# A change to a kernel

A Trainium2 kernel in raw Bass. Each change is traced through the code before it is run; then its result is given, and at the end why.

## The inputs

From the reference program:

~~~python
D_MODEL = 1024
BATCH = 1
SEQ = 2048
DEPTH = 1
CHUNK = 64
SSD_EXPAND = 2
SSD_INNER = SSD_EXPAND * D_MODEL
SSD_HEADDIM = 64
SSD_HEADS = SSD_INNER // SSD_HEADDIM
SSD_GROUPS = 4
SSD_STATE = 128
SSD_CONV = 4
SSD_CONV_DIM = SSD_INNER + 2 * SSD_GROUPS * SSD_STATE
DT_MIN = 0.001
DT_MAX = 0.1
SC_WIDTH = D_MODEL
SC_CONV = 3
N_BRANCHES = 2
_S0 = SSD_INNER
_S1 = _S0 + SSD_CONV_DIM
_S2 = _S1 + SSD_HEADS
_S3 = _S2 + SC_WIDTH
_S4 = _S3 + SC_WIDTH
_S5 = _S4 + SC_WIDTH
IN_DIM = _S5 + N_BRANCHES * D_MODEL
IN_SPLITS = (_S0, _S1, _S2, _S3, _S4, _S5)
N_EXPERTS = 32
TOP_K = 4
EXPERT_FF = D_MODEL
SWIGLU_LIMIT = 7.0
SWIGLU_ALPHA = 1.702
DN_ALPHA = (2.0 * DEPTH) ** 0.25
DN_BETA = (8.0 * DEPTH) ** -0.25
LN_EPS = 1e-5
RMS_EPS = 1e-5
N_ADA = 6
kernel_name = 'hybrid_ssd_shortconv_moe_deepnorm'
_drawn_inputs = setup_inputs
def setup_inputs(seed: int = 0) -> dict:
    key = jax.random.key(seed)
    ks = jax.random.split(key, 26)
    L, D = DEPTH, D_MODEL
    def nrm(k, shape, scale):
        return jax.random.normal(k, shape, jnp.float32) * scale
    dt0 = jnp.exp(jax.random.uniform(ks[7], (L, SSD_HEADS), jnp.float32,
                                     minval=math.log(DT_MIN), maxval=math.log(DT_MAX)))
    return {
        'x': nrm(ks[0], (BATCH, SEQ, D), 1.0),
        'c': nrm(ks[1], (BATCH, D), 1.0),
        'w_ada': nrm(ks[2], (L, D, N_ADA * D), D ** -0.5),
        'b_ada': nrm(ks[3], (L, N_ADA * D), 0.02),
        'w_in': nrm(ks[4], (L, D, IN_DIM), D ** -0.5),
        'conv_ssd_w': nrm(ks[5], (L, SSD_CONV, SSD_CONV_DIM), SSD_CONV ** -0.5),
        'conv_ssd_b': nrm(ks[6], (L, SSD_CONV_DIM), 0.02),
        'dt_bias': dt0 + jnp.log(-jnp.expm1(-dt0)),
        'a_log': jnp.log(jax.random.uniform(ks[8], (L, SSD_HEADS), jnp.float32, minval=1.0, maxval=16.0)),
        'd_skip': 1.0 + nrm(ks[9], (L, SSD_HEADS), 0.02),
        'ssd_norm_w': 1.0 + nrm(ks[10], (L, SSD_INNER), 0.02),
        'w_ssd_out': nrm(ks[11], (L, SSD_INNER, D), DN_BETA * SSD_INNER ** -0.5),
        'conv_short_w': nrm(ks[12], (L, SC_CONV, SC_WIDTH), SC_CONV ** -0.5),
        'w_short_out': nrm(ks[13], (L, SC_WIDTH, D), DN_BETA * SC_WIDTH ** -0.5),
        'b_gate': nrm(ks[14], (L, N_BRANCHES * D), 0.02),
        'w_o': nrm(ks[15], (L, D, D), DN_BETA * D ** -0.5),
        'ln1_g': 1.0 + nrm(ks[16], (L, D), 0.02),
        'ln1_b': nrm(ks[17], (L, D), 0.02),
        'w_router': nrm(ks[18], (L, D, N_EXPERTS), D ** -0.5),
        'b_router': nrm(ks[19], (L, N_EXPERTS), 0.01),
        'w_gu': nrm(ks[20], (L, N_EXPERTS, D, 2 * EXPERT_FF), D ** -0.5),
        'b_gu': nrm(ks[21], (L, N_EXPERTS, 2 * EXPERT_FF), 0.02),
        'w_down': nrm(ks[22], (L, N_EXPERTS, EXPERT_FF, D), DN_BETA * EXPERT_FF ** -0.5),
        'b_down': nrm(ks[23], (L, N_EXPERTS, D), 0.02),
        'ln2_g': 1.0 + nrm(ks[24], (L, D), 0.02),
        'ln2_b': nrm(ks[25], (L, D), 0.02),
    }
def setup_inputs(seed=0):
    import zlib
    import numpy as np
    out = dict(_drawn_inputs(seed))
    spreads = {}
    factors = {'conv_ssd_b': 8.0,
     'd_skip': 25.625,
     'ssd_norm_w': 24.592,
     'b_gate': 8.0,
     'b_router': 4.356,
     'b_gu': 8.0,
     'b_down': 8.0,
     'ln2_g': 8.285,
     'ln2_b': 8.033}
    for name, (base, spread) in spreads.items():
        noise = np.random.default_rng([zlib.crc32(name.encode()), seed]).standard_normal(out[name].shape)
        drawn = base * np.exp(spread * noise) if base else spread * noise
        out[name] = __import__('jax').numpy.asarray(drawn.astype(out[name].dtype))
    for name, factor in factors.items():
        out[name] = (out[name] * factor).astype(out[name].dtype)
    return out
~~~

## The kernel

This version passes the check below. Parts that the changes do not touch are left out, as marked.

~~~python
import math
from contextlib import ExitStack
import concourse.bass as bass
from concourse import mybir
F32 = mybir.dt.float32
F32R = mybir.dt.float32r
I32 = mybir.dt.int32
U32 = mybir.dt.uint32
ALU = mybir.AluOpType
ACT = mybir.ActivationFunctionType
AX = mybir.AxisListType
P = 128
D = 1024
SEQ = 2048
KD = D // P
TT = SEQ // P
INNER = 2 * D
HEADS = 32
HD = 64
GROUPS = 4
HG = HEADS // GROUPS
NSTATE = 128
CONV = 4
# ... lines 24 to 32 left out
BANK = 512
N_Z = INNER // P
N_XBC = (INNER + 2 * GROUPS * NSTATE) // P
# ... lines 36 to 39 left out
ROW_XBC = 0
ROW_Z = ROW_XBC + N_XBC
ROW_Q = ROW_Z + N_Z
ROW_GATE = ROW_Q + N_SC
# ... lines 44 to 48 left out
SH1, SC1 = 0, KD
# ... lines 50 to 53 left out
def wait(eng, sem, value):
    if isinstance(value, int) and value <= 0:
        return
    eng.wait_ge(sem, value)
def apart(eng, S):
    eng.sem_inc(S.passed, 1)
# ... lines 60 to 81 left out
class Chain:
    def __init__(self, eng, sem):
        self.eng, self.sem, self.n, self.k = eng, sem, 0, 0
# ... lines 85 to 92 left out
def stack(ctx, nc, phase):
    def sb(name, shape, dt=F32):
        return ctx.enter_context(nc.sbuf_tensor(f"{phase}_{name}", shape, dt))
    def ps(name, shape, dt=F32):
        return ctx.enter_context(nc.psum_tensor(f"{phase}_ps_{name}", shape, dt))
    return sb, ps
def product(pe, out, lhs, rhs, steps):
    parts = ((0, 0), (0, 1), (1, 0))
    for k in range(steps):
        for n, (a, b) in enumerate(parts):
            last = pe.matmul(out, lhs[a](k), rhs[b](k), start=(k == 0 and n == 0), stop=(k == steps - 1 and n == 2))
    return last
# ... lines 105 to 140 stand in the diff
            b = (g - 1) * self.GROUP + j
            apart(pool, S)
            pool.dma_start(S.ada_d[0:1, b * BANK:(b + 1) * BANK], self.strip(self.bias[g - 1], j)).then_inc(self.row_out, 16)
# ... lines 144 to 153 stand in the diff
        sb, ps = stack(ctx, nc, "nin")
        R = 4
# ... lines 156 to 164 stand in the diff
        st = [sb(f"st{i}", [P, 2, 6]) for i in range(R)]
        mv = [sb(f"mv{i}", [P, 2]) for i in range(R)]
# ... lines 167 to 176 stand in the diff
                                      "bias_zero", "plus_one", "dt_rounded", "dt_split"))
        bgu_in, bgu_plus, bgu_out = sem("nin_bgu_in"), sem("nin_bgu_plus"), sem("nin_bgu_out")
# ... lines 179 to 213 stand in the diff
                pool.memset(S.eps[:], EPS).then_inc(consts, 1)
                pool.wait_ge(consts, 2)
                pool.affine_select(out=S.tri[:], in_=S.ones[:], pattern=[[1, P]], compare_op=ALU.is_ge, fill=0.0,
                                   base=0, channel_multiplier=-1).then_inc(consts, 1)
# ... lines 218 to 229 stand in the diff
                pool.dma_start(S.b_gu_d[:, 0:FF], A["b_gu"][:, 0:FF]).then_inc(bgu_out, 16)
# ... lines 231 to 235 left out
                pool.wait_ge(bias_in, 16 * GROUP * (NG - 1))
                for g in range(1, NG):
                    for j in range(GROUP):
                        if ((g - 1) * GROUP + j) * BANK // D == ADA_SC2:
                            one = S.ones[j * STRIP:j * STRIP + 1, 0:1].to_broadcast([1, BANK])
                            pool.tensor_tensor(M.strip(M.bias[g - 1], j), M.strip(M.bias[g - 1], j), one, ALU.add).then_inc(plus_one, 1)
                M.store(pool, S, 1)
                pool.wait_ge(plus_one, 2)
# ... lines 244 to 270 stand in the diff
                last.then_inc(turned, 1)
# ... lines 272 to 285 stand in the diff
                def root(t):
# ... lines 287 to 306 stand in the diff
                for t in range(TT + 2):
# ... lines 308 to 310 left out
                        act.wait_ge(table, 2)
# ... lines 312 to 321 stand in the diff
            def _(dve):
                def statistics(t):
                    s = t % R
                    dve.wait_ge(x_in[s], 16 * (t // R + 1))
                    for half in range(2):
                        dve.bn_stats(st[s][:, half, :], xt[s][:, half * BANK:(half + 1) * BANK]).then_inc(halves, 1)
# ... lines 328 to 337 left out
                def low(t):
                    dve.wait_ge(rounded, t + 1)
                    cols = slice(t * P, (t + 1) * P)
                    dve.tensor_tensor(h_lo[:, :, cols], ht[t % 2][:], h_hi[:, :, cols].bitcast(F32),
                                      ALU.subtract).then_inc(split, 1)
                columns = psC.rearrange("p m j -> p j m")
                half = GROUP // 2
                def by_block(t):
# ... lines 346 to 353 stand in the diff
                shift, scale = slice(SH1, SH1 + KD), slice(SC1, SC1 + KD)
                dve.tensor_tensor(by_block(S.modT[:, shift]), columns[:, 0:half, :], by_block(b_col[:, shift]), ALU.add).then_inc(table, 1)
                dve.tensor_tensor(by_block(b_col[:, scale]), columns[:, half:GROUP, :], by_block(b_col[:, scale]), ALU.add).then_inc(biased, 1)
                dve.wait_ge(biased, 1)
                dve.tensor_scalar(S.modT[:, scale], b_col[:, scale], 1.0, None, ALU.add).then_inc(table, 1)
                for t in range(TT + 3):
# ... lines 360 to 364 left out
                        low(t - 3)
# ... lines 366 to 373 stand in the diff
    with ExitStack() as ctx:
        sb, ps = stack(ctx, nc, "dec")
        W = TT * HEADS
        bias, alog, loads = S.dt_bias, S.dt_alog, S.dt_in
# ... lines 378 to 380 left out
        e = sb("e", [P, W])
        u = sb("u", [P, W])
        um = sb("um", [P, W])
        zero = sb("zero", [P, W])
# ... lines 385 to 393 stand in the diff
            sem("dec_stored"), sem("dec_tail"))
        heads_done, heads_kept = M.heads_done, M.heads_kept
        def per_tile(t):
            return t[:].rearrange("p (t h) -> p t h", h=HEADS)
# ... lines 398 to 408 stand in the diff
            @block.tensor
            def _(pe):
                steps_of(pe, M, h_hi, h_lo, slice(SEQ - P, SEQ)).then_inc(heads_done, 1)
                for t in range(TT):
# ... lines 413 to 447 stand in the diff
                chain.step(dve.scalar_tensor_tensor(out=av[:], in0=v[:], scalar=-1.0, in1=v[:], op0=ALU.mult, op1=ALU.max))
# ... lines 449 to 460 left out
                dve.scalar_tensor_tensor(out=per_tile(la), in0=per_tile(S.dt), scalar=-1.0,
                                         in1=a[:].unsqueeze(1).to_broadcast([P, TT, HEADS]), op0=ALU.mult,
                                         op1=ALU.mult).then_inc(la_ready, 1)
                dve.wait_ge(sums, 1)
                dve.tensor_copy(S.acum[:], psA[:]).then_inc(la_ready, 1)
# ... lines 466 to 484 stand in the diff
            sp.dma_start(w[:], A["w_in_t"][bass.ds(n * P, P), :].rearrange("p (k m) -> p k m", k=KD)).then_inc(w_in, 16)
        def round_w(act, n, s):
            act.wait_ge(w_in, 16 * n + 16)
            wait(act, done, n - 1)
            act.copy(w_hi[s][:], w[:]).then_inc(w_rounded, 1)
        def split_w(dve, n, s):
            dve.wait_ge(w_rounded, n + 1)
# ... lines 492 to 497 stand in the diff
        sb, ps = stack(ctx, nc, "prj")
        TB = SEQ // BANK
        ob = [sb(f"out{i}", [P, SEQ]) for i in range(2)]
        c_sb = sb("c", [P, SEQ])
        cx = sb("cx", [P, SEQ])
# ... lines 503 to 509 stand in the diff
        zero = sb("zero", [P, D])
# ... lines 511 to 515 left out
        def kinds(eng, xbc, z, short):
# ... lines 517 to 524 left out
            with eng.Fori(0, N_SC // 2) as r:
                for s in range(2):
                    for part in range(2):
                        short(C0 + r * 4 + s * 2 + part, r * 2 + s, s, part)
# ... lines 529 to 539 stand in the diff
                    sp.dma_start(S.parts_d[i * HEADS:(i + 1) * HEADS, :], part).then_inc(parts_out, 16)
                def load(q, s):
                    if not (isinstance(q, int) and 2 * q + s < 2):
                        load_w(sp, 2 * q + s)
                pipeline(sp, N_WHOLE, 2, [(0, load)])
                load_w(sp, N_WHOLE)
            @block.tensor
# ... lines 547 to 552 stand in the diff
                        last = product(pe, psP[s][:, b * BANK:(b + 1) * BANK],
                                       [lambda k, x=x: x[:, k, :] for x in (w_hi[s], w_lo[s])],
                                       [lambda k, x=x: x[:, k, b * BANK:(b + 1) * BANK] for x in (h_hi, h_lo)], KD)
                    last.then_inc(done, 1)
                pipeline(pe, N_WHOLE, 2, [(0, tile)])
# ... lines 558 to 564 stand in the diff
                    wait(act, stored[s], 8 * (ROW_XBC + i - s))
                    act.activation(ob[s][:], psP[s][:], ACT.Identity, bias=cb[:, bass.ds(i, 1)],
                                   scale=cw[:, bass.ds(i * CONV + CONV - 1, 1)]).then_inc(act_part, 1)
                    act.wait_ge(drained, n + 1)
                    act.activation(ob[s][:], ob[s][:], ACT.Silu).then_inc(act_out, 1)
                def z(n, i, s):
                    ahead(n, s)
                    act.wait_ge(stored[s], 8 * (ROW_Z + i - s))
                    act.activation(ob[s][:], psP[s][:], ACT.Silu).then_inc(act_out, 1)
                def short(n, i, s, part):
                    ahead(n, part)
# ... lines 576 to 582 stand in the diff
                act.copy(middle.bitcast(F32R), sums).then_inc(sums_high, 1)
                act.wait_ge(parts_out, 48)
                act.wait_ge(params, 64)
                kinds(act, xbc, z, short)
            @block.vector
# ... lines 588 to 594 stand in the diff
                    chain.item(i, CONV - 2)
                    for shift in range(1, CONV):
                        ins = dve.scalar_tensor_tensor(out=ob[s][:, shift:], in0=psP[s][:, :SEQ - shift],
# ... lines 598 to 609 left out
                def short(n, i, s, part):
                    ahead(n, part)
                    first = N_XBC * (CONV - 2)
# ... lines 613 to 616 left out
                    if part == 1:
                        dve.wait_ge(done, n + 1)
                        dve.tensor_tensor(cx[:], psP[part][:], c_sb[:], ALU.mult).then_inc(drained, 1)
# ... lines 620 to 624 left out
                        for shift in range(1, SCONV):
                            chain.step(dve.scalar_tensor_tensor(out=ob[s][:, shift:], in0=cx[:, :SEQ - shift],
# ... lines 627 to 633 stand in the diff
                dve.wait_ge(sums_high, 2)
                dve.wait_ge(sums_rest, 1)
                dve.tensor_tensor(low, sums, middle, ALU.subtract).then_inc(sums_rest, 1)
# ... lines 637 to 657 left out
def scan_tiles(nc, A, S, sem, sems, h_hi, h_lo, w_hi, w_lo, gb, w_split, done, load_w, round_w, split_w):
    with ExitStack() as ctx:
        sb, ps = stack(ctx, nc, "ssd")
        GT = HG * HD // P
# ... lines 662 to 664 left out
        STEPS = 3 * KD
        PER = BANKS * STEPS // UNITS
        HALF = PER // 2
        NOUT = 3
        HH = HG // 2
        PARTS = 3 * HEADS
# ... lines 671 to 688 left out
        psP = ps("p", [P, 2, BANK])
        psA = ps("acum", [P, HG, P])
# ... lines 691 to 707 left out
        def heads(t, u):
# ... lines 709 to 716 left out
        def bank_rows(B):
            n = B // TB
            row = ROW_Q + n // 3 if is_q(B) else ROW_GATE + n // 3 * 2 + n % 3
# ... lines 720 to 724 left out
        with nc.Block() as block:
            @block.sync
            def _(sp):
                def load_x(u):
                    g, c = place(u)
                    s, cols = u % 2, slice(c * P, (c + 1) * P)
                    wait(sp, turned, u - 1)
                    wait(sp, cs_ready, later(u - 2) if u > 1 else 0)
                    wait(sp, xs_ready, u - 1)
                    apart(sp, S)
                    for dst, row in ((bT[s], ROW_XBC + N_Z + g), (cT[s], ROW_XBC + N_Z + GROUPS + g)):
                        sp.dma_start(dst[:], S.rows_d[row * P:(row + 1) * P, cols]).then_inc(xb_in[s], 16)
                    row = ROW_XBC + g * GT
                    sp.dma_start(xT[s][:], S.rows_d[row * P:(row + GT) * P, cols].rearrange("(a p) t -> p a t", p=P)).then_inc(xb_in[s], 16)
# ... lines 739 to 743 left out
                def load_z(u):
# ... lines 745 to 747 left out
                    row = ROW_Z + g * GT
# ... lines 749 to 772 left out
            def _(pe):
                def bank_step(i):
                    B, k, part = i // STEPS, i % STEPS // 3, i % 3
# ... lines 776 to 807 left out
                def back(u):
# ... lines 809 to 815 left out
                    for h in range(HG):
                        rows, cols = slice(h % 2 * HD, (h % 2 + 1) * HD), slice(h // 2 * P, (h // 2 + 1) * P)
# ... lines 818 to 907 left out
            def _(dve):
                def spread_sums(u, half):
# ... lines 910 to 912 left out
                    first = g * HG + half * HH
# ... lines 914 to 991 left out
def branches(nc, A, S, sem, sems):
    with ExitStack() as ctx:
        sb, ps = stack(ctx, nc, "brn")
        KY, KQ = INNER // P, KD
        ITEMS = KY + KQ
        NU = D // P
        TB = SEQ // BANK
        NRAW, NSQ = 8, 4
# ... lines 1000 to 1006 left out
        HALF = ITEMS // 2
        w = [sb(f"w{c}", [P, HALF, P]) for c in range(2)]
        w_hi = [sb(f"w_hi{i}", [P, ITEMS, P], F32R) for i in range(2)]
        w_lo = [sb(f"w_lo{i}", [P, ITEMS, P], F32R) for i in range(2)]
# ... lines 1011 to 1014 left out
        psA = [ps(f"a{i}", [P, BANK]) for i in range(2)]
        psB = [ps(f"b{i}", [P, BANK]) for i in range(2)]
        psQ = ps("squares", [P, BANK])
        raw_in, w_in, gates_in = sems("brn_raw", NRAW), sems("brn_w", 2), sems("brn_gates", 2)
# ... lines 1019 to 1034 left out
                def load_w(u, n, s, tb):
                    for c in range(2):
                        wait(sp, w_split, 2 * u - 1 + c)
                        apart(sp, S)
                        sp.dma_start(w[c][:], A["w_branch_t"][bass.ds(n * P, P), c * HALF * P:(c + 1) * HALF * P]
                                     .rearrange("p (k m) -> p k m", k=HALF)).then_inc(w_in[c], 16)
# ... lines 1041 to 1045 left out
                def load(u, n, s, tb):
                    load_w(u, n, s, tb)
                    load_gates(u, n, s, tb)
# ... lines 1049 to 1100 left out
                def round_w(u, n, s):
                    wait(act, unit_done, u - 1)
                    for c in range(2):
                        act.wait_ge(w_in[c], 16 * u + 16)
                        act.copy(w_hi[s][:, c * HALF:(c + 1) * HALF, :], w[c][:]).then_inc(w_rounded, 1)
# ... lines 1106 to 1135 left out
                def split_w(u, n, s):
                    for c in range(2):
                        part = slice(c * HALF, (c + 1) * HALF)
                        dve.wait_ge(w_rounded, 2 * u + c + 1)
                        dve.tensor_tensor(w_lo[s][:, part, :], w[c][:], w_hi[s][:, part, :].bitcast(F32), ALU.subtract).then_inc(w_split, 1)
# ... lines 1141 to 1218 left out
        sb, ps = stack(ctx, nc, "mix")
# ... lines 1220 to 1231 left out
        R = 4
        def ring(name, shape, dt=F32):
            return [sb(f"{name}{i}", shape, dt) for i in range(R)]
        xt, r, x1, xn = ring("x", [P, D]), ring("r", [P, D]), ring("x1", [P, D]), ring("xn", [P, D])
# ... lines 1236 to 1239 left out
        psT = ps("t", [P, KD, P])
        psL = ps("logits", [P, BANK])
        par_in, wo_rounded, wo_split = (sem(f"mix_{n}") for n in ("params", "wo_rounded", "wo_split"))
# ... lines 1243 to 1260 left out
                def load_x(t):
                    wait(sp, summed, t - R + 1)
                    apart(sp, S)
                    sp.dma_start(xt[t % R][:], A["x"][t * P:(t + 1) * P, :]).then_inc(x_in[t % R], 16)
# ... lines 1265 to 1457 left out
def route(nc, A, S, sem, sems):
    with ExitStack() as ctx:
        sb, ps = stack(ctx, nc, "rt")
        E = EXPERTS
# ... lines 1462 to 1496 left out
        psR = ps("rank", [P, TT * E])
        psC = ps("count", [P, TT * E])
        psK = ps("tokens", [P, BANK])
        psE = ps("experts", [P, BANK])
# ... lines 1501 to 1620 left out
def experts(nc, A, S, sem, sems):
    with ExitStack() as ctx:
        sb, ps = stack(ctx, nc, "moe")
        F2 = 2 * FF
        KF = FF // P
        NB = 4
        U = 2048
# ... lines 1628 to 1633 left out
        w_hi, w_lo = ([sb(f"{n}{i}", [P, U], F32R) for i in range(NB)] for n in ("w_hi", "w_lo"))
# ... lines 1635 to 1641 left out
        psD = ps("down", [P, D])
        psT = ps("t", [P, KD, P])
# ... lines 1644 to 1891 left out
def combine(nc, A, S, sem, sems, out):
    with ExitStack() as ctx:
        sb, ps = stack(ctx, nc, "fin")
        R = 6
        Y = 4
        B = 4
# ... lines 1898 to 1911 left out
        psT = sums[0:E3, 2 * D:2 * D + SEQ]
# ... lines 1913 to 1918 left out
        with nc.Block() as block:
# ... lines 1920 to 1941 left out
            def _(pe):
# ... lines 1943 to 1947 left out
                for t in range(TT):
# ... lines 1949 to 1952 left out
                    for c in range(D // BANK):
                        cols = slice(c * BANK, (c + 1) * BANK)
                        pe.matmul(psB[t % B][:, cols], alpha[:], S.rows_of(t)[:, cols], start=True, stop=False)
                    pe.wait_ge(gated, t + 1)
                    for c in range(D // BANK):
                        cols = slice(c * BANK, (c + 1) * BANK)
# ... lines 1959 to 1963 left out
                    for c in range(D // BANK):
                        cols = slice(c * BANK, (c + 1) * BANK)
# ... lines 1966 to 1992 left out
            def _(dve):
# ... lines 1994 to 2016 left out
                dve.tensor_scalar(alpha[:], S.ident[:], DN_ALPHA, None, ALU.mult).then_inc(alpha_ready, 1)
# ... lines 2018 to 2022 left out
                dve.tensor_tensor(d_part[low, :], psT[low, :], d_high[low, :].bitcast(F32), ALU.subtract).then_inc(dense_ready, 1)
                dve.wait_ge(bdn_high, 1)
                dve.wait_ge(bdn_gated, 1)
                dve.tensor_tensor(b_part[mid, :], b_dn[mid, :], b_high[mid, :].bitcast(F32), ALU.subtract).then_inc(bdn_ready, 1)
# ... lines 2027 to 2031 left out
def build(nc, A, out):
    with ExitStack() as top:
        in_use = []
        def sem(name):
            in_use.append(nc.alloc_semaphore(name=name))
            return in_use[-1]
# ... lines 2038 to 2041 left out
        def sems(name, n):
            return [sem(f"{name}{i}") for i in range(n)]
        def dram(name, shape, dt=F32):
            return nc.dram_tensor(name, shape, dt).ap()
        S = Shared()
        S.passed = nc.alloc_semaphore(name="passed")
        S.ada_d = dram("ada_scratch", (1, 4 * D))
        S.rows_d = dram("rows_scratch", (N_ROWS * P, SEQ))
        S.acum_d = dram("acum_scratch", (HEADS, SEQ))
        S.parts_d = dram("parts_scratch", (3 * HEADS, SEQ))
        S.y_d = dram("y_scratch", (INNER, SEQ))
        S.mixin_d = dram("mixin_scratch", (D, SEQ))
        S.x1_d = dram("x1_scratch", (SEQ, D))
        S.h2_d = dram("h2_scratch", (SEQ, D))
        S.b_gu_d = dram("b_gu_scratch", (EXPERTS, 2 * FF))
        S.sum_d = dram("sum_scratch", (SEQ + P, D))
        sb, _ = stack(top, nc, "keep")
        S.ident = sb("ident", [P, P])
        S.tri = sb("tri", [P, P])
        S.ones = sb("ones", [P, P])
        S.eps = sb("eps", [P, 1])
        with ExitStack() as ctx:
            sb, _ = stack(ctx, nc, "table")
            S.modT = sb("modT", [P, 2 * KD])
            S.silu_c = sb("silu_c", [P, KD])
# ... lines 2067 to 2069 left out
            S.chunk_decay = sb("chunk_decay", [P, TT * HEADS])
            with ExitStack() as hctx:
                sb, _ = stack(hctx, nc, "h")
# ... lines 2073 to 2087 stand in the diff
        S.logits = sb("logits", [P, TT * EXPERTS])
        S.dense = S.logits
        S.slot_token = sb("slot_token", [P, MOE_COLS], I32)
        S.slot_home = sb("slot_home", [P, MOE_COLS], I32)
        S.slot_prob = sb("slot_prob", [P, MOE_COLS])
        S.expert = sb("expert", [P, MOE_COLS], I32)
        S.fresh = sb("fresh", [P, MOE_COLS], I32)
        S.tiles = sb("tiles", [P, 3], I32)
        with ExitStack() as mctx:
            sb, _ = stack(mctx, nc, "mix")
            S.wo, S.m = [sb(f"wo{i}", [P, D]) for i in range(4)], [sb(f"m{i}", [P, KD, P]) for i in range(2)]
            S.ta, S.mixin_out = [sb(f"out{i}", [P, BANK]) for i in range(2)], sems("brn_stored", 2)
            S.wo_in, S.m_in = sems("mix_wo", 4), sems("mix_in", 2)
            branches(nc, A, S, sem, sems)
            mix_out(nc, A, S, sem, sems)
        sb, _ = stack(top, nc, "keep")
        S.w_gu = [sb(f"w_gu{c}", [P, D * 2 * FF // GU_ROWS]) for c in range(GU_ROWS // P)]
        S.gu_in, S.x1_in = sems("gu_in", len(S.w_gu)), sems("x1_in", len(S.w_gu))
        S.rows_of = lambda t: S.w_gu[t // 4][:, t % 4 * D:(t % 4 + 1) * D]
        route(nc, A, S, sem, sems)
        experts(nc, A, S, sem, sems)
        combine(nc, A, S, sem, sems, out)
        in_use.append(S.passed)
        release_semaphores()
def layouts(i):
# ... lines 2113 to 2116 left out
    w_in = i["w_in"][0]
# ... lines 2118 to 2136 left out
        "w_in_t": col_tiles(w_main),
# ... lines 2138 to 2162 left out
    arrays, A = {}, {}
# ... lines 2164 to 2166 left out
        A[name] = nc.dram_tensor(f"in_{name}", a.shape, mybir.dt.from_np(a.dtype), kind="ExternalInput").ap()
# ... lines 2168 to 2171 left out
~~~

## The check

Each version is built for the chip and then run in the instruction-level simulator with its race detector on. The run must end, and the outputs must be finite and agree with the reference within bounds. A version can fail by a data race, a semaphore race, a deadlock, NaN or inf, wrong values, a read of memory that it has not written, or a refusal by the build. The simulator fills memory that was never written with NaN and refuses most reads of bytes that still belong to an earlier tile.

## Change 1, to the kernel above

~~~diff
--- before.py
+++ after.py
@@ -105,36 +105,23 @@
 class Rows:
     GROUP = 4
     W = GROUP * BANK
+    HALF = W // 2
     STRIP = P // GROUP
-    def __init__(self, ctx, nc, sem, sems):
+    PARTS = 2 * KD
+    def __init__(self, ctx, nc, sem):
         sb, ps = stack(ctx, nc, "mod")
-        self.wa = [sb(f"w{i}", [P, self.W]) for i in range(3)]
         self.bias = [sb(f"bias{g}", [P, BANK]) for g in range(2)]
         self.heads = sb("heads", [HEADS, SEQ])
         self.dt_hi, self.dt_lo = (sb(f"dt_{n}", [P, KD, HEADS], F32R) for n in ("hi", "lo"))
-        self.psR = [ps(f"row{i}", [P, BANK]) for i in range(2)]
-        self.psH = [ps(f"heads{i}", [P, BANK]) for i in range(2)]
-        self.w_in = sems("mod_w", len(self.wa))
+        self.psR = ps("row", [P, BANK])
+        self.psH = ps("heads", [P, BANK])
         self.chunk_done, self.row_added, self.row_out, self.heads_done, self.heads_kept = (
             sem(f"mod_{n}") for n in ("chunk", "row_added", "row_out", "heads_done", "heads_kept"))
     def strip(self, t, j):
         return t[j * self.STRIP:j * self.STRIP + 1, :]
-    def load(self, sp, S, A, i):
-        g, k = i // KD, i % KD
-        wait(sp, self.chunk_done, i - len(self.wa) + 1)
-        apart(sp, S)
-        sp.dma_start(self.wa[i % len(self.wa)][:],
-                     A["w_ada"][k * P:(k + 1) * P, g * self.W:(g + 1) * self.W]).then_inc(self.w_in[i % len(self.wa)], 16)
-    def chunk(self, pe, S, i):
-        g, k = i // KD, i % KD
-        pe.wait_ge(self.w_in[i % len(self.wa)], 16 * (i // len(self.wa) + 1))
-        for j in range(self.GROUP):
-            last = pe.matmul(self.strip(self.psR[g % 2], j), S.silu_c[:, k:k + 1],
-                             self.wa[i % len(self.wa)][:, j * BANK:(j + 1) * BANK], start=k == 0, stop=k == KD - 1)
-        last.then_inc(self.chunk_done, 1)
     def add(self, dve, g):
-        dve.wait_ge(self.chunk_done, (g + 1) * KD)
-        dve.tensor_tensor(self.bias[g - 1][:], self.psR[g % 2][:], self.bias[g - 1][:], ALU.add).then_inc(self.row_added, 1)
+        dve.wait_ge(self.chunk_done, (g + 1) * self.PARTS)
+        dve.tensor_tensor(self.bias[g - 1][:], self.psR[:], self.bias[g - 1][:], ALU.add).then_inc(self.row_added, 1)
     def store(self, pool, S, g):
         pool.wait_ge(self.row_added, g)
         for j in range(self.GROUP):
@@ -144,10 +131,16 @@
         pool.wait_ge(self.row_out, 16 * self.GROUP * g)
 def steps_of(pe, M, h_hi, h_lo, cols, ks=range(KD)):
     b = cols.start // BANK
-    out = M.psH[b % 2][0:HEADS, cols.start - b * BANK:cols.stop - b * BANK]
+    out = M.psH[0:HEADS, cols.start - b * BANK:cols.stop - b * BANK]
     for k in ks:
         for n, (w, h) in enumerate(((M.dt_hi, h_hi), (M.dt_hi, h_lo), (M.dt_lo, h_hi))):
             last = pe.matmul(out, w[:, k, :], h[:, k, cols], start=(k == 0 and n == 0), stop=(k == KD - 1 and n == 2))
+    return last
+def project_bank(pe, S, w_hi, w_lo, h_hi, h_lo, b, ks=range(KD)):
+    cols = slice(b * BANK, (b + 1) * BANK)
+    for k in ks:
+        for n, (w, h) in enumerate(((w_hi, h_hi), (w_hi, h_lo), (w_lo, h_hi))):
+            last = pe.matmul(S.psP0[:, cols], w[:, k, :], h[:, k, cols], start=(k == 0 and n == 0), stop=(k == KD - 1 and n == 2))
     return last
 def front(nc, A, S, sem, sems, M, h_hi, h_lo):
     with ExitStack() as ctx:
@@ -156,9 +149,12 @@
         GROUP = 4
         W = GROUP * BANK
         NG = 6 * D // W
-        NWA = len(M.wa)
+        NWA = 4
         STRIP = P // GROUP
+        PARTS = M.PARTS
         assert W == 2 * D and NG == 3
+        wa = [sb(f"w{i}", [P, M.HALF]) for i in range(NWA)]
+        w_in = sems("nin_w", NWA)
         cT = sb("cT", [P, KD])
         b_col = sb("b_col", [P, 2 * KD])
         xt = [sb(f"x{i}", [P, D]) for i in range(R)]
@@ -167,10 +163,11 @@
         sd = [sb(f"sd{i}", [P, 1]) for i in range(R)]
         rs = [sb(f"rs{i}", [P, 1]) for i in range(R)]
         ht = [sb(f"h{i}", [P, KD, P]) for i in range(2)]
-        kept = sb("kept", [P, BANK])
+        kept = M.bias[1]
         b_up = M.heads[:, FF:2 * FF]
-        psT = [ps(f"t{i}", [P, KD, P]) for i in range(2)]
-        psC = M.psH[1][:, 0:BANK // P * GROUP].rearrange("p (m j) -> p m j", j=GROUP)
+        KH = KD // 2
+        psT = [ps(f"t{i}", [P, KH, P]) for i in range(2)]
+        psC = S.psP0[:, 3 * BANK:3 * BANK + BANK // P * GROUP].rearrange("p (m j) -> p m j", j=GROUP)
         x_in = sems("nin_x", R)
         small_in, col_in, consts, silu_done, first_kept, turned, biased, table, bias_in, bias_zero, plus_one, dt_rounded, dt_split = (
             sem(f"nin_{n}") for n in ("small", "col", "consts", "silu", "first_kept", "turned", "biased", "table", "bias",
@@ -179,35 +176,38 @@
         halves, stats, sqrt_done, inverse, normed, transposed, modulated, rounded, split = (
             sem(f"nin_{n}") for n in ("halves", "stats", "sqrt", "inverse", "normed", "transposed", "modulated", "rounded", "split"))
         def chunks_with(t):
-            return [KD + i for i in range(KD) if i * 3 // 2 == t]
+            return range(PARTS + 2 * t, PARTS + 2 * t + 2)
         with nc.Block() as block:
             @block.sync
             def _(sp):
                 def load_w(i):
-                    M.load(sp, S, A, i)
+                    g, k, half = i // PARTS, i // 2 % KD, i % 2
+                    wait(sp, M.chunk_done, i - NWA + 1)
+                    apart(sp, S)
+                    first = g * W + half * M.HALF
+                    sp.dma_start(wa[i % NWA][:], A["w_ada"][k * P:(k + 1) * P, first:first + M.HALF]).then_inc(w_in[i % NWA], 16)
                 def load_x(t):
-                    wait(sp, transposed, t - R + 1)
+                    wait(sp, transposed, 2 * (t - R + 1))
                     apart(sp, S)
                     sp.dma_start(xt[t % R][:], A["x"][t * P:(t + 1) * P, :]).then_inc(x_in[t % R], 16)
                 sp.dma_start(cT[:], A["cT"]).then_inc(small_in, 16)
-                for i in range(KD):
+                for i in range(PARTS):
                     load_w(i)
                     if i == NWA - 1:
                         sp.dma_start(b_col[:], A["b_adaT"]).then_inc(col_in, 16)
-                    if i == KD - 2:
+                    if i == PARTS - 3:
                         load_x(0)
                 for t in range(1, R):
                     load_x(t)
                 sp.dma_start(S.dt_w, A["w_dt"].rearrange("p (k n) -> p k n", k=KD)).then_inc(S.dt_in, 16)
                 sp.dma_start(S.dt_bias, A["dt_bias"][0].partition_broadcast(P)).then_inc(S.dt_in, 16)
                 sp.dma_start(S.dt_alog, A["a_log"][0].partition_broadcast(P)).then_inc(S.dt_in, 16)
+                sp.dma_start(S.prj_w[:], A["w_in_t"][0:P, :].rearrange("p (k m) -> p k m", k=KD)).then_inc(S.prj_in, 16)
                 for t in range(TT):
+                    if t + R < TT:
+                        load_x(t + R)
                     for i in chunks_with(t):
                         load_w(i)
-                    if t + R < TT:
-                        load_x(t + R)
-                for i in range(2 * KD, 2 * KD + NWA):
-                    load_w(i)
             @block.gpsimd
             def _(pool):
                 pool.memset(S.ones[:], 1.0).then_inc(consts, 1)
@@ -218,12 +218,14 @@
                 pool.affine_select(out=S.ident[:], in_=S.ones[:], pattern=[[1, P]], compare_op=ALU.is_equal, fill=0.0,
                                    base=0, channel_multiplier=-1).then_inc(consts, 1)
                 pool.memset(kept[:], 0.0).then_inc(consts, 1)
-                for part in M.bias:
-                    pool.memset(part[:], 0.0).then_inc(bias_zero, 1)
-                pool.wait_ge(bias_zero, 2)
-                pool.wait_ge(M.chunk_done, KD)
+                pool.memset(M.bias[0][:], 0.0).then_inc(bias_zero, 1)
+                pool.wait_ge(bias_zero, 1)
+                pool.wait_ge(M.chunk_done, PARTS)
                 pool.dma_start(b_up, A["b_gu"][:, FF:2 * FF]).then_inc(bgu_in, 16)
                 for g in range(1, NG):
+                    if g == 2:
+                        pool.wait_ge(turned, 1)
+                        apart(pool, S)
                     for j in range(GROUP):
                         b = g * GROUP + j
                         pool.dma_start(M.strip(M.bias[g - 1], j), A["b_ada"][0:1, b * BANK:(b + 1) * BANK]).then_inc(bias_in, 16)
@@ -244,27 +246,41 @@
                 pool.wait_ge(bgu_out, 32)
             @block.tensor
             def _(pe):
+                def chunk(i):
+                    g, k, half = i // PARTS, i // 2 % KD, i % 2
+                    pe.wait_ge(w_in[i % NWA], 16 * (i // NWA + 1))
+                    if i == PARTS:
+                        pe.wait_ge(first_kept, 1)
+                    if i == 2 * PARTS:
+                        pe.wait_ge(M.row_added, 1)
+                    for j in range(2):
+                        last = pe.matmul(M.strip(M.psR, 2 * half + j), S.silu_c[:, k:k + 1], wa[i % NWA][:, j * BANK:(j + 1) * BANK],
+                                         start=k == 0, stop=k == KD - 1)
+                    last.then_inc(M.chunk_done, 1)
                 def turn(t):
                     pe.wait_ge(normed, t + 1)
-                    wait(pe, modulated, t - 1)
-                    for k in range(KD):
-                        last = pe.transpose(psT[t % 2][:, k, :], xt[t % R][:, k * P:(k + 1) * P], S.ident[:])
-                    last.then_inc(transposed, 1)
+                    for half in range(2):
+                        wait(pe, modulated, 2 * t + half - 1)
+                        for k in range(KH):
+                            m = half * KH + k
+                            last = pe.transpose(psT[half][:, k, :], xt[t % R][:, m * P:(m + 1) * P], S.ident[:])
+                        last.then_inc(transposed, 1)
                 def steps(b, quarter):
                     if quarter == 0:
                         pe.wait_ge(dt_split, 1)
+                        pe.wait_ge(S.w_split, 1)
                         pe.wait_ge(split, 4 * (b + 1))
-                        if b == 2:
-                            pe.wait_ge(M.heads_kept, 1)
-                    last = steps_of(pe, M, h_hi, h_lo, slice(b * BANK, (b + 1) * BANK), range(2 * quarter, 2 * quarter + 2))
+                        wait(pe, M.heads_kept, b)
+                    ks = range(2 * quarter, 2 * quarter + 2)
+                    last = steps_of(pe, M, h_hi, h_lo, slice(b * BANK, (b + 1) * BANK), ks)
                     if quarter == 3:
                         last.then_inc(M.heads_done, 1)
+                    project_bank(pe, S, S.w_hi0, S.w_lo0, h_hi, h_lo, b, ks)
                 pe.wait_ge(consts, 5)
-                for part in M.psR:
-                    pe.matmul(part[:], kept[:, 0:P], kept[:], start=True, stop=True)
+                pe.matmul(M.psR[:], kept[:, 0:P], kept[:], start=True, stop=True)
                 pe.wait_ge(silu_done, 1)
-                for i in range(KD):
-                    M.chunk(pe, S, i)
+                for i in range(PARTS):
+                    chunk(i)
                 pe.wait_ge(first_kept, 1)
                 for m in range(BANK // P):
                     last = pe.matmul(psC[:, m, :], kept[:, m * P:(m + 1) * P], S.ident[:, 0:P:STRIP], start=True, stop=True)
@@ -272,14 +288,14 @@
                 for t in range(TT):
                     turn(t)
                     for i in chunks_with(t):
-                        M.chunk(pe, S, i)
+                        chunk(i)
                     for b in range(3):
                         if 0 <= t - 4 * b - 6 < 4:
                             steps(b, t - 4 * b - 6)
                 steps(2, 2)
                 steps(2, 3)
                 pe.wait_ge(split, TT - 1)
-                pe.wait_ge(M.heads_kept, 2)
+                pe.wait_ge(M.heads_kept, 3)
                 steps_of(pe, M, h_hi, h_lo, slice(3 * BANK, SEQ - P))
             @block.scalar
             def _(act):
@@ -287,20 +303,20 @@
                     act.wait_ge(stats, t + 1)
                     act.activation(sd[t % R][:], mv[t % R][:, 1:2], ACT.Sqrt, bias=S.eps[:]).then_inc(sqrt_done, 1)
                 def modulate(t):
-                    half = t % 2
-                    act.wait_ge(transposed, t + 1)
                     wait(act, split, t - 1)
-                    for k in range(KD):
-                        last = act.activation(ht[half][:, k, :], psT[half][:, k, :], ACT.Identity,
-                                              bias=S.modT[:, SH1 + k:SH1 + k + 1], scale=S.modT[:, SC1 + k:SC1 + k + 1])
-                    last.then_inc(modulated, 1)
-                    act.wait_ge(modulated, t + 1)
-                    act.copy(h_hi[:, :, t * P:(t + 1) * P], ht[half][:]).then_inc(rounded, 1)
+                    for half in range(2):
+                        act.wait_ge(transposed, 2 * t + half + 1)
+                        for k in range(half * KH, (half + 1) * KH):
+                            last = act.activation(ht[t % 2][:, k, :], psT[half][:, k - half * KH, :], ACT.Identity,
+                                                  bias=S.modT[:, SH1 + k:SH1 + k + 1], scale=S.modT[:, SC1 + k:SC1 + k + 1])
+                        last.then_inc(modulated, 1)
+                    act.wait_ge(modulated, 2 * t + 2)
+                    act.copy(h_hi[:, :, t * P:(t + 1) * P], ht[t % 2][:]).then_inc(rounded, 1)
                 def keep_heads(b):
                     act.wait_ge(M.heads_done, b + 1)
                     if b == 2:
                         act.wait_ge(bgu_out, 32)
-                    act.copy(M.heads[:, b * BANK:(b + 1) * BANK], M.psH[b % 2][0:HEADS, :]).then_inc(M.heads_kept, 1)
+                    act.copy(M.heads[:, b * BANK:(b + 1) * BANK], M.psH[0:HEADS, :]).then_inc(M.heads_kept, 1)
                 act.wait_ge(small_in, 16)
                 act.activation(S.silu_c[:], cT[:], ACT.Silu).then_inc(silu_done, 1)
                 act.wait_ge(consts, 5)
@@ -312,10 +328,12 @@
                     if t == 4:
                         act.wait_ge(S.dt_in, 48)
                         act.copy(M.dt_hi[:], S.dt_w).then_inc(dt_rounded, 1)
+                        act.wait_ge(S.prj_in, 16)
+                        act.copy(S.w_hi0[:], S.prj_w[:]).then_inc(S.w_rounded, 1)
                     if t >= 2:
                         modulate(t - 2)
                     for b in range(2):
-                        if t == 4 * b + 12:
+                        if t == 4 * b + 10:
                             keep_heads(b)
                 keep_heads(2)
             @block.vector
@@ -346,8 +364,8 @@
                     return t.rearrange("p (j m) -> p j m", j=half)
                 statistics(0)
                 dve.wait_ge(consts, 5)
-                dve.wait_ge(M.chunk_done, KD)
-                dve.tensor_copy(kept[:], M.psR[0][:]).then_inc(first_kept, 1)
+                dve.wait_ge(M.chunk_done, PARTS)
+                dve.tensor_copy(kept[:], M.psR[:]).then_inc(first_kept, 1)
                 statistics(1)
                 dve.wait_ge(turned, 1)
                 dve.wait_ge(col_in, 16)
@@ -366,8 +384,11 @@
                     if t == 4:
                         dve.wait_ge(dt_rounded, 1)
                         dve.tensor_tensor(M.dt_lo[:], S.dt_w, M.dt_hi[:].bitcast(F32), ALU.subtract).then_inc(dt_split, 1)
-                    if t == 14:
+                        dve.wait_ge(S.w_rounded, 1)
+                        dve.tensor_tensor(S.w_lo0[:], S.prj_w[:], S.w_hi0[:].bitcast(F32), ALU.subtract).then_inc(S.w_split, 1)
+                    if t == 9:
                         dve.wait_ge(bias_in, 16 * GROUP * (NG - 1))
+                        dve.wait_ge(plus_one, 2)
                         M.add(dve, 1)
                 dve.wait_ge(split, TT)
 def decay(nc, A, S, sem, sems, M, h_hi, h_lo):
@@ -385,9 +406,9 @@
         ln = sb("ln", [P, W])
         la = sb("la", [P, W])
         acT = M.heads
-        psA, psE = M.psH
+        psA, psE = ps("a", [P, BANK]), ps("e", [P, BANK])
         psD = psA
-        psAT = ps("acumT", [HEADS, SEQ])
+        psAT = (M.psH, M.psR)
         dt_done, link, exp_a, exp_v, ln_u, la_ready, sums, turned, copied, stored, tail = (
             sem("dec_dt"), sem("dec_link"), sem("dec_exp_a"),
             sem("dec_exp_v"), sem("dec_ln"), sem("dec_la"), sem("dec_sums"), sem("dec_turned"), sem("dec_copied"),
@@ -398,11 +419,7 @@
         with nc.Block() as block:
             @block.sync
             def _(sp):
-                apart(sp, S)
-                sp.dma_start(S.prj_w[:], A["w_in_t"][0:P, :].rearrange("p (k m) -> p k m", k=KD)).then_inc(S.prj_in, 16)
-                for i in range(2 * KD + len(M.wa), 3 * KD):
-                    M.load(sp, S, A, i)
-                sp.wait_ge(copied, 1)
+                sp.wait_ge(copied, 4)
                 apart(sp, S)
                 sp.dma_start(S.acum_d, acT[:]).then_inc(stored, 16)
                 sp.wait_ge(stored, 16)
@@ -413,35 +430,40 @@
                     pe.wait_ge(heads_kept, t * P // BANK + 1)
                     last = pe.transpose(psD[:, t * HEADS:(t + 1) * HEADS], acT[:, t * P:(t + 1) * P], S.ident[0:HEADS, 0:HEADS])
                 last.then_inc(dt_done, 1)
-                for i in range(2 * KD, 3 * KD):
-                    M.chunk(pe, S, i)
+                project_bank(pe, S, S.w_hi0, S.w_lo0, h_hi, h_lo, 3, range(4))
                 pe.wait_ge(la_ready, 1)
                 pe.matmul(psA[:], S.tri[:], la[:], start=True, stop=True)
                 pe.matmul(psE[:], S.ones[:], la[:], start=True, stop=True).then_inc(sums, 1)
-                for t in range(TT):
-                    last = pe.matmul(psAT[:, t * P:(t + 1) * P], la[:, t * HEADS:(t + 1) * HEADS], S.tri[:],
-                                     start=True, stop=True)
-                last.then_inc(turned, 1)
+                pe.wait_ge(M.row_added, 2)
+                for b in range(4):
+                    wait(pe, copied, b - 1)
+                    for t in range(4 * b, 4 * b + 4):
+                        last = pe.matmul(psAT[b % 2][0:HEADS, t % 4 * P:(t % 4 + 1) * P], la[:, t * HEADS:(t + 1) * HEADS], S.tri[:],
+                                         start=True, stop=True)
+                    last.then_inc(turned, 1)
             @block.scalar
             def _(act):
                 act.wait_ge(loads, 48)
                 act.activation(a[:], alog, ACT.Exp).then_inc(exp_a, 1)
                 act.wait_ge(heads_done, 4)
-                act.copy(acT[:, 3 * BANK:SEQ], M.psH[1][0:HEADS, :]).then_inc(heads_kept, 1)
+                act.copy(acT[:, 3 * BANK:SEQ], M.psH[0:HEADS, :]).then_inc(heads_kept, 1)
                 act.wait_ge(link, 2)
                 act.activation(e[:], av[:], ACT.Exp, scale=-1.0).then_inc(exp_v, 1)
                 act.wait_ge(link, 3)
                 act.activation(ln[:], u[:], ACT.Ln).then_inc(ln_u, 1)
                 act.wait_ge(sums, 1)
                 act.activation(S.chunk_decay[:], psE[:], ACT.Exp).then_inc(tail, 1)
+                for b in range(4):
+                    act.wait_ge(turned, b + 1)
+                    act.copy(acT[:, b * BANK:(b + 1) * BANK], psAT[b % 2][0:HEADS, :]).then_inc(copied, 1)
                 act.wait_ge(link, 12)
                 act.activation(S.decay[:], v[:], ACT.Exp).then_inc(tail, 1)
-                act.wait_ge(turned, 1)
-                act.copy(acT[:], psAT[:]).then_inc(copied, 1)
                 act.wait_ge(tail, 2)
+                act.wait_ge(copied, 4)
             @block.vector
             def _(dve):
                 chain = Chain(dve, link)
+                M.add(dve, 2)
                 dve.wait_ge(loads, 48)
                 dve.wait_ge(dt_done, 1)
                 chain.step(dve.tensor_tensor(per_tile(v), per_tile(psD), bias.unsqueeze(1).to_broadcast([P, TT, HEADS]), ALU.add))
@@ -466,19 +488,19 @@
                 dve.wait_ge(la_ready, 2)
                 dve.wait_ge(tail, 1)
                 chain.step(dve.tensor_tensor(v[:], psE[:], S.acum[:], ALU.subtract))
-                M.add(dve, 2)
             @block.gpsimd
             def _(pool):
                 M.store(pool, S, 2)
-def project(nc, A, S, sem, sems, h_hi, h_lo):
+def project(nc, A, S, sem, sems, h_hi, h_lo, first_psum):
     with ExitStack() as ctx:
         sb, _ = stack(ctx, nc, "prj")
         TB = SEQ // BANK
         w, w_in = S.prj_w, S.prj_in
-        w_hi = [sb(f"w_hi{i}", [P, KD, P], F32R) for i in range(2)]
-        w_lo = [sb(f"w_lo{i}", [P, KD, P], F32R) for i in range(2)]
+        w_hi = [S.w_hi0, sb("w_hi1", [P, KD, P], F32R)]
+        w_lo = [S.w_lo0, sb("w_lo1", [P, KD, P], F32R)]
         gb = sb("gate_b", [P, N_GATE])
-        params, w_rounded, w_split, done = sem("prj_params"), sem("prj_w_rounded"), sem("prj_w_split"), sem("prj_done")
+        w_rounded, w_split = S.w_rounded, S.w_split
+        params, done = sem("prj_params"), sem("prj_done")
         def load_w(sp, n):
             wait(sp, w_split, n)
             apart(sp, S)
@@ -492,6 +514,7 @@
             wait(dve, done, n - 1)
             dve.tensor_tensor(w_lo[s][:], w[:], w_hi[s][:].bitcast(F32), ALU.subtract).then_inc(w_split, 1)
         whole_tiles(nc, A, S, sem, sems, h_hi, h_lo, w_hi, w_lo, gb, params, w_split, done, load_w, round_w, split_w)
+        first_psum.close()
         scan_tiles(nc, A, S, sem, sems, h_hi, h_lo, w_hi, w_lo, gb, w_split, done, load_w, round_w, split_w)
 def whole_tiles(nc, A, S, sem, sems, h_hi, h_lo, w_hi, w_lo, gb, params, w_split, done, load_w, round_w, split_w):
     with ExitStack() as ctx:
@@ -503,7 +526,7 @@
         cw = sb("conv_w", [P, N_XBC * CONV])
         cb = sb("conv_b", [P, N_XBC])
         sw = sb("short_w", [P, N_SC * SCONV])
-        psP = [ps(f"p{i}", [P, SEQ]) for i in range(2)]
+        psP = [S.psP0, ps("p1", [P, SEQ])]
         stored = sems("prj_stored", 2)
         filled, act_out, act_part, drained, link = (
             sem("prj_filled"), sem("prj_act_out"), sem("prj_act_part"), sem("prj_drained"), sem("prj_link"))
@@ -529,11 +552,10 @@
         with nc.Block() as block:
             @block.sync
             def _(sp):
-                apart(sp, S)
+                load_w(sp, 1)
                 for dst, name in ((cw, "conv_w"), (cb, "conv_b"), (sw, "short_w"), (gb, "b_gateT")):
                     sp.dma_start(dst[:], A[name]).then_inc(params, 16)
                 sp.dma_start(sums, S.acum_d).then_inc(sums_in, 16)
-                load_w(sp, 1)
                 for i, part in enumerate((high, middle, low)):
                     sp.wait_ge((sums_high, sums_high, sums_rest)[i], (1, 2, 2)[i])
                     apart(sp, S)
@@ -547,6 +569,9 @@
             def _(pe):
                 def tile(q, s):
                     n = 2 * q + s
+                    if isinstance(q, int) and n == 0:
+                        project_bank(pe, S, w_hi[0], w_lo[0], h_hi, h_lo, 3, range(4, KD)).then_inc(done, 1)
+                        return
                     pe.wait_ge(w_split, n + 1)
                     wait(pe, drained, n - 1)
                     for b in range(TB):
@@ -558,7 +583,8 @@
             @block.scalar
             def _(act):
                 def ahead(n, s):
-                    round_w(act, n + 1, 1 - s)
+                    if not (isinstance(n, int) and n == 0):
+                        round_w(act, n + 1, 1 - s)
                     act.wait_ge(done, n + 1)
                 def xbc(n, i, s):
                     ahead(n, s)
@@ -576,7 +602,7 @@
                     if part == 0:
                         act.wait_ge(drained, n)
                         act.copy(c_sb[:], psP[part][:]).then_inc(act_part, 1)
-                round_w(act, 0, 0)
+                round_w(act, 1, 1)
                 act.wait_ge(sums_in, 16)
                 act.copy(high.bitcast(F32R), sums).then_inc(sums_high, 1)
                 act.wait_ge(sums_rest, 1)
@@ -588,7 +614,8 @@
             def _(dve):
                 chain = Chain(dve, link)
                 def ahead(n, s):
-                    split_w(dve, n + 1, 1 - s)
+                    if not (isinstance(n, int) and n == 0):
+                        split_w(dve, n + 1, 1 - s)
                 def xbc(n, i, s):
                     ahead(n, s)
                     dve.wait_ge(act_part, i + 1)
@@ -627,7 +654,7 @@
                                                                 scalar=sw[:, bass.ds(i * SCONV + SCONV - 1 - shift, 1)],
                                                                 in1=ob[s][:, shift:], op0=ALU.mult, op1=ALU.add))
                         chain.end()
-                split_w(dve, 0, 0)
+                split_w(dve, 1, 1)
                 dve.wait_ge(params, 64)
                 dve.wait_ge(sums_high, 1)
                 dve.tensor_tensor(sums, sums, high, ALU.subtract).then_inc(sums_rest, 1)
@@ -2073,15 +2100,20 @@
                 h_hi = sb("hi", [P, KD, SEQ], F32R)
                 h_lo = sb("lo", [P, KD, SEQ], F32R)
                 S.prj_w, S.prj_in = sb("w_in", [P, KD, P]), sem("prj_w")
+                S.w_hi0, S.w_lo0 = sb("w_hi0", [P, KD, P], F32R), sb("w_lo0", [P, KD, P], F32R)
+                S.w_rounded, S.w_split = sem("prj_w_rounded"), sem("prj_w_split")
+                first_psum = hctx.enter_context(ExitStack())
+                _, ps = stack(first_psum, nc, "prj")
+                S.psP0 = ps("p0", [P, SEQ])
                 n, parts = KD * HEADS, "p (k n) -> p k n"
                 S.dt_w = S.chunk_decay[:, 0:n].rearrange(parts, k=KD)
                 S.dt_bias, S.dt_alog = S.chunk_decay[:, n:n + HEADS], S.chunk_decay[:, n + HEADS:n + 2 * HEADS]
                 S.dt_in = sem("dt_in")
                 with ExitStack() as dctx:
-                    M = Rows(dctx, nc, sem, sems)
+                    M = Rows(dctx, nc, sem)
                     front(nc, A, S, sem, sems, M, h_hi, h_lo)
                     decay(nc, A, S, sem, sems, M, h_hi, h_lo)
-                project(nc, A, S, sem, sems, h_hi, h_lo)
+                project(nc, A, S, sem, sems, h_hi, h_lo, first_psum)
         release_semaphores()
         sb, _ = stack(top, nc, "keep")
         S.probs = sb("probs", [P, TT * TOPK])
~~~

### Trace

1. Inventory, in diff order.
- `Rows`: one `psR`, one `psH`; `wa` and its semaphores move out; `add` counts in `PARTS` = 16.
- `steps_of` uses the one `psH`; new `project_bank` writes `S.psP0`.
- `front`: four `wa` of [128,1024] and `w_in`; `kept = M.bias[1]`; `psT` halves of [128,4,128]; `psC` in bank 3 of `psP0`.
- sync: 16 half chunks, doubled `transposed` count, early `prj_w` load. Pool: one bias memset, a `turned` wait at g=2.
- tensor: `chunk`, split `turn`, `project_bank` in `steps`. ACT: split `modulate`, `w_hi0`, `keep_heads` at t=10 and 14. DVE: `w_lo0`, `add` at t=9.
- `decay`: own `psA`, `psE`; `psAT` = (`psH`, `psR`) in four turns; `add(2)` first.
- `project`/`whole_tiles`: `w_hi0`, `w_lo0`, `psP0` shared; tile 0 finishes k=4..7 of bank 3; starts with tile 1.
- `build`: new tensors, semaphores and `first_psum`, closed before the scan.

2. PSUM space. Front: `psP0` 4 banks, `psR` 1, `psH` 1, `psT` 2×1 = 8. Decay: 4+1+1+`psA`+`psE` = 8. Whole tiles: `psP0` 4 + `p1` 4 = 8. At `first_psum.close()` the `p1` tensor is already released, so `p0` is the last live PSUM tensor. All fit exactly.

3. SBUF. In front, the three 8 KiB `wa` become four of 4 KiB (-8), `kept` goes (-2), `w_hi0`/`w_lo0` come (+8): net -2 KiB. Decay loses 24 and gains 8. Whole tiles replace two of their own tensors by the shared ones. No growth anywhere.

4. `kept` shares `M.bias[1]`. Does the bias DMA hit it too early? Pool memsets it (fifth `consts`), PE reads it for the zero matmul, DVE overwrites it (`first_kept`), PE reads it for `psC` and increments `turned`. Pool holds `pool.wait_ge(turned, 1)` before the g=2 strips. Rows outside the strips keep the zeros copied from the zeroed `psR`, so `add` over all 128 rows reads written, finite bytes.

5. `psR` single bank. Chunk i: g=i//16, k=i//2%8, half=i%2. Chunk 0 writes strips 0,1 and chunk 1 strips 2,3, with `wa` columns starting at g·2048+half·1024, which match. Each strip is its own quadrant; the Trainium skill's PSUM page says a start flag clears bits per bank × quadrant, so half 1's start leaves strips 0,1 accumulating. Chunk 16 waits `first_kept`; chunk 32 waits `row_added` 1; decay's reuse waits `row_added` 2. DVE never reads while PE writes.

6. `wa` ring. `load_w(i)` waits `chunk_done` i-3, so chunk i-4 is finished: i=4 waits 1, i=47 waits 44. The PE wait is 16·(i//4+1). The last load, 47, is consumed at t=15, so none remains for decay.

7. `turn`/`modulate`. Half h of tile t waits `modulated` 2t+h-1, exactly the count after tile t-1 half h: t=0 none, t=1 needs 1 and 2, t=15 needs 29 and 30. ACT waits `transposed` 2t+h+1. `load_x(t)` waits 2(t-3), i.e. tile t-4 fully read. `ht[t%2]` is guarded by `split` t-1, which covers tile t-2.

8. Can PE at chunk 32 (t=8) and DVE at t=9 block one another? `add(1)` needs `chunk_done` 32, last chunk 31 at PE t=7. Before it, DVE needs `low(6)`, from ACT `modulate(6)` after `turn(6)`, and x tiles: tile 12 or lower is issued once `turn(8)` is done, and PE performs `turn(8)` before chunk 32. Pool reaches `plus_one` after `bias_in` and `turned`; `M.store(pool, S, 1)`, which needs `row_added`, comes later. The few hidden Pool lines belong to the `b_gu` path. No printed cycle.

9. `steps` against `keep_heads`. Steps(0,3) run at PE t=9. ACT t=10 runs `modulate(8)` and then `keep_heads(0)`; PE `turn(9)` needs `modulated` 18, which that same `modulate(8)` gives before. PE t=10 waits `heads_kept` 1 only after `turn(10)`, which needs `modulate(9)` at ACT t=11; ACT gets there since `heads_done` 1 came from PE t=9. Likewise b=1: steps(1,3) at t=13, kept at ACT t=14. Steps(2,3) follow the loop, then `keep_heads(2)`, then PE waits 3. Had `keep_heads` asked for t=10 work it would cycle; it does not.

10. First weights. The `prj_w` DMA is issued before the sync loop; ACT t=4 waits `prj_in` 16 and rounds; DVE t=4 waits `w_rounded` 1, splits; PE steps wait `w_split` 1. DVE's earlier `low(1)` needs ACT t=3 only. Ordered.

11. `psP0` bank 3 holds `psC`, read by DVE before its loop. PE's `project_bank` writes banks 0..2 in front; bank 3 first in decay, after the block. There k=0..3 starts the group, and `whole_tiles` does k=4..7 with start false, stop at k=7. Nothing else touches that bank between, so the has-written bits persist and the sum is complete. Term order and operands equal `product`.

12. Decay. `heads_done` reaches 3+1=4, `heads_kept` likewise. Transposes go to `psA`; DVE reads it before `la_ready`, after which PE overwrites it. b=0 uses `psH`, whose last ACT read gave `heads_kept` 4, already waited by PE; b=1 uses `psR`, after `row_added` 2; b=2 waits `copied` 1, b=3 waits 2. ACT writes `acT` after `turned`, hence after the transposes. Sync stores after `copied` 4. ACT runs the copies before `link` 12; PE needs nothing from DVE beyond `la_ready` and `row_added`, so no cycle. `chunk_decay` gives `tail` 1 first, so DVE's `psE` read is not concurrent with ACT's.

13. `whole_tiles`. `load_w(1)` waits `w_split` 1, then the count is 32; `round_w(1,1)` waits 32 and `w_rounded` becomes 2; `split_w(1,1)` makes `w_split` 2; PE tile 1 waits 2. At n=1, `round_w(2,0)` waits `done` 1, so `w_hi0` is free; `load_w(2)` waits `w_split` 2. At n=0 ACT skips rounding but waits `done` 1; DVE waits `act_part` 1.

14. Does n=0 arrive as a Python int? For PE, `pipeline(pe, N_WHOLE, 2, ...)` has the form of the sync call, whose `isinstance(q, int)` skip is required by the earlier counts, so q=0 is peeled. For ACT and DVE, the body of `kinds` is left out; `xbc` using `wait(act, stored[s], ...)` where `z` uses plain `wait_ge` fits a peeled zero. A non-peeled form would round tile 1 twice; no printed line shows it.

15. Weighing. No fault follows from the printed lines. The riskiest access is PE's reuse of `psR` at chunk 32 against DVE's `add(1)`, closed by `pe.wait_ge(M.row_added, 1)`; the residue is the hidden body of `kinds`. The forecast is a pass.

Verdict before the run: it passes the check (chance of passing: 84 in 100).

### Result

The version passed the check. It also gave the right result on a Trainium2 chip.

## Why change 1 passed

A near version failed with a data race:

~~~text
PsumBankConflict: PSUM bank conflict (core 0): Activation READ(mod_ps_heads) and the earlier PE WRITE(mod_ps_heads) both use PSUM bank 5, partitions 0-31, and nothing orders them: the earlier instruction is PE instruction #433 and engine Activation is only synchronized with PE instructions through #421.
Prior Instruction I-1335 :  PE Matmult wait:S[mod_heads_kept]>=3 out=[dt.float32@mod_ps_heads_set+352:[[512, 128], [1, 32]]] in=[dt.float32@keep_ident_set:[[128, 32], [1, 32]], dt.float32@mod_heads_set+1408:[[2048, 32], [1, 128]]] start_tensor_calc=True stop_tensor_calc=True is_transpose=True tile_size=(32, 128) tile_position=(0, 0) 
[cut]
~~~

From that version to this one:

~~~diff
--- before.py
+++ after.py
@@ -408,5 +408,5 @@
         acT = M.heads
         psA, psE = ps("a", [P, BANK]), ps("e", [P, BANK])
-        psD = M.psH
+        psD = psA
         psAT = (M.psH, M.psR)
         dt_done, link, exp_a, exp_v, ln_u, la_ready, sums, turned, copied, stored, tail = (
~~~

The easiest place to break was the handover of `psH` at the start of `decay`. With one heads bank left, `steps_of` writes the last block into `psH`, and ACT reads it only after `act.wait_ge(heads_done, 4)`. PE goes straight on to its transposes, whose wait is `heads_kept` at `t * P // BANK + 1`. For t=0..11 that is at most 3, already reached in `front`, so those twelve transposes are not ordered after ACT's copy. `psD = psA` sends them to a bank of their own.

The near version had `psD = M.psH`. Its message names a PE write to `mod_ps_heads` at +352 that waits `heads_kept>=3`: 352 = 11·32 and the input offset 1408 = 11·128, so it is t=11. ACT was synchronized only through #421, likely the last `steps_of` matmul, and 433 is twelve later. The cut message does not print the ACT instruction; it is likely `act.copy(acT[:, 3 * BANK:SEQ], M.psH[0:HEADS, :])`.

The kernel before the change was safe because `psD` was `psH[0]` and that copy read `psH[1]`. The later reuse of `psH` by `psAT[0]` is safe, since PE has by then waited `heads_kept` 4 at t=12. The rule that unordered accesses by two engines to one bank and quadrant conflict comes from the message and the PSUM page.

The trace in hindsight. Step 12 decided it: it says "Transposes go to psA" and closes the reuse of `psH` through `heads_kept` 4. It did not say why the transposes need another bank: for t=0..11 their wait is at most 3, so nothing keeps them from overlapping ACT's copy. Step 15 ranked `psR` at chunk 32 highest, while the near run shows this handover to be a place where a one-name edit breaks the kernel. Step 14 rested on left-out lines of `kinds`, and step 8 on hidden Pool lines; the passing result settles both doubts for the simulator, and the stated chip run gave the right result too.

To carry over. When two PSUM banks are merged into one, recheck each write that used to land in the other bank: compute its wait value per iteration and see whether it already holds before the remaining reader of the merged bank has finished.
